# A change to a kernel

A Trainium2 kernel in raw Bass. Each change is traced through the code before it is run; then its result is given, and at the end why.

## The inputs

From the reference program:

~~~python
D_MODEL = 1024
BATCH = 1
SEQ = 512
DEPTH = 1
CHUNK = 64
CONV_CH = D_MODEL
CONV_WIDTH = 31
SG_WIDTH = D_MODEL
SG_HEADS = 8
SG_HEAD_DIM = SG_WIDTH // SG_HEADS
SG_BLOCK = 128
N_GROUPS = 4
EXPERTS_PER_GROUP = 8
N_EXPERTS = N_GROUPS * EXPERTS_PER_GROUP
TOP_K = 2
D_EXPERT = D_MODEL // 2
EXPERT_BLOCK = 256
IN_COLS = 2 * CONV_CH + 2 * SG_WIDTH + 2 * D_MODEL
EPS = 1e-6
N_HEADS_A = 8
HEAD_DIM_A = 64
N_IDX_HEADS = 16
IDX_DIM = 64
TOPK_MAX = 256
N_HEADS_B = 8
QK_NOPE_DIM = 64
QK_ROPE_DIM = 32
V_DIM_B = 64
Q_LORA = 384
KV_LORA = 256
D_MIX = N_HEADS_A * HEAD_DIM_A + N_HEADS_B * V_DIM_B
D_FF = 2816
ROPE_THETA = 10000.0
Q_BLOCK = 128
PROJ_SIZES = (
    N_HEADS_A * HEAD_DIM_A,
    HEAD_DIM_A,
    HEAD_DIM_A,
    N_IDX_HEADS * IDX_DIM,
    IDX_DIM,
    N_IDX_HEADS,
    Q_LORA,
    KV_LORA,
    QK_ROPE_DIM,
)
D_PROJ = sum(PROJ_SIZES)
_drawn_inputs = setup_inputs
def setup_inputs(seed=0):
    out = dict(first_inputs(seed))
    for name, value in second_inputs(seed + 1).items():
        if name != "x":
            out[name + "_2"] = value
    return out
def setup_inputs(seed=0):
    import zlib
    import numpy as np
    out = dict(_drawn_inputs(seed))
    spreads = {}
    factors = {'conv_ln_g': 2.897,
     'sg_ln_g': 3.708,
     'sg_ln_b': 3.307,
     'b_sg': 4.55,
     'b_router_group': 3.818,
     'b_router_expert': 4.312,
     'g_q_lat_2': 5.801,
     'g_kv_lat_2': 3.269,
     'g_ffn2_2': 3.158}
    for name, (base, spread) in spreads.items():
        noise = np.random.default_rng([zlib.crc32(name.encode()), seed]).standard_normal(out[name].shape)
        drawn = base * np.exp(spread * noise) if base else spread * noise
        out[name] = __import__('jax').numpy.asarray(drawn.astype(out[name].dtype))
    for name, factor in factors.items():
        out[name] = (out[name] * factor).astype(out[name].dtype)
    return out
~~~

## The kernel

This version passes the check below. Parts that the changes do not touch are left out, as marked.

~~~python
from contextlib import ExitStack
import numpy as np
import concourse.bass as bass
from concourse import mybir
P = 128
T = 512
TT = T // P
D = 1024
KT = D // P
EPS = 1e-6
CONV_W = 31
PAD = CONV_W - 1
# ... lines 13 to 30 left out
HA, HDA, HI, HB = 8, 64, 16, 8
NOPE, ROPE, VB = 64, 32, 64
QL, KVL = 384, 256
C_QA, C_KA, C_VA, C_QI = 0, 512, 576, 640
C_KI, C_WI, C_CQ, C_CKV, C_KR = 1664, 1728, 1744, 2128, 2384
TOPK = 128
RAW, SPLIT = 4, 2
WSLOTS = 3
CK, CN = 2, 512
# ... lines 40 to 54 left out
C_MIX, G_MIX, N_MIX = 138, 31, 5
C_MO, G_MO = 158, 36
ROWS_G = (G_WO, G_DN[0], G_MO, G_DN[1])
TURNED = (19, 32, 39)
K_ID, K_ONE, K_UP, K_RA, K_RB = 0, 128, 256, 384, 512
K_CB = 640
# ... lines 61 to 91 left out
    rope = ((p >= NOPE) & (p < NOPE + ROPE))[:, None]
# ... lines 93 to 95 left out
def program(nc, A, out):
    with ExitStack() as ctx:
# ... lines 98 to 118 left out
        with nc.sbuf_tensor("expert_down_third", [P, 2 * SPLIT * CK * CN], F32) as wd3_:
# ... lines 120 to 122 left out
        stat_mean = sb("stat_mean", T)
        stat_std = sb("stat_std", T)
        eps_col = eps_t[:, 0:1]
        sq_ = sb("sq", 2 * T)
        junk = sb("unused_squares", T)
        def tiles(t, n=T):
            return t[:, :].rearrange("p (k n) -> p k n", n=n)
        xT, sq = tiles(xT_), tiles(sq_)
# ... lines 131 to 133 left out
        ident, ones = const[:, K_ID:K_ID + P], const[:, K_ONE:K_ONE + P]
        at = {}
# ... lines 136 to 149 left out
        def col(name, k):
            o, n = at[name]
            return vec[:, o + k:o + k + 1]
# ... lines 153 to 156 left out
        AR = 25600
        with ExitStack() as c1:
            hhi_ = c1.enter_context(nc.sbuf_tensor("h_hi", [P, KT * T], F32R))
            hlo_ = c1.enter_context(nc.sbuf_tensor("h_lo", [P, KT * T], F32R))
            with nc.sbuf_tensor("arena1", [P, AR + 112], F32) as ar1:
# ... lines 162 to 176 left out
            with nc.sbuf_tensor("arena3", [P, AR], F32) as ar3:
                pass
        with nc.sbuf_tensor("expert_input", [P, 2 * KT * T], F32) as hx_:
            pass
        hhi, hlo = tiles(hhi_), tiles(hlo_)
# ... lines 182 to 217 left out
        psum = ctx.enter_context(nc.psum_tensor("psum", [P, 8, T], F32))
# ... lines 219 to 230 left out
        evac = [sem("psum_group_read0"), sem("psum_group_read1")]
# ... lines 232 to 245 left out
        rsq_r = sem("rows_squared")
# ... lines 247 to 261 left out
        sq_r = sem("square_ready")
        sq_u = sem("square_summed")
# ... lines 264 to 266 left out
        std_r = sem("root_ready")
# ... lines 268 to 270 left out
        def seen(g):
            return g // 2 + 1 + sum(1 for g0 in TURNED if g0 <= g and g0 % 2 == g % 2)
        def group_read(eng, g):
            if g >= 0:
                eng.wait_ge(evac[g % 2], seen(g))
        chain = {"d": 0}
        def dlink(eng, ins):
            chain["d"] += 1
            ins.then_inc(dchain, 1)
            eng.wait_ge(dchain, chain["d"])
        cnt = dict.fromkeys(("sq_act", "sq_pe", "inverse"), 0)
        cnt["rsq"], cnt["rroot"], cnt["mean"] = 5 * TT, TT + 3, 3
        def square(eng, src, gain=1.0):
# ... lines 284 to 287 left out
        def squares(eng, src, tile_wait, n=KT, gain=None):
            for k in range(n):
                tile_wait(k)
                square(eng, src[:, k, :], 1.0 if gain is None else gain[:, k:k + 1])
        def sum_squares(eng, b, n=KT):
            for k in range(n):
                eng.wait_ge(sq_r, cnt["sq_pe"] + 1)
                eng.matmul(psum[:, b, :], ones, sq[:, cnt["sq_pe"] % 2, :], start=(k == 0),
                           stop=(k == n - 1)).then_inc(sq_u, 1)
                cnt["sq_pe"] += 1
        def root(eng, b, width=D):
            eng.wait_ge(sq_u, cnt["sq_act"])
            eng.activation(stat_std[:, :], psum[:, b, :], ACT.Sqrt, bias=eps_col, scale=1.0 / width).then_inc(std_r, 1)
        def inverse(eng):
            cnt["inverse"] += 1
            eng.wait_ge(std_r, cnt["inverse"])
            dlink(eng, eng.reciprocal(stat_std[:, :], stat_std[:, :]))
# ... lines 305 to 368 left out
        def load_chunk(eng, c, slot, src, second=None, n2=0):
            if not isinstance(c, int) or c >= RAW:
                eng.wait_ge(w_lo, c - RAW + 1)
            if second is None:
                eng.dma_start(raw[:, slot, :, :], src).then_inc(w_raw[slot], 16)
            else:
                eng.dma_start(raw[:, slot, :, 0:CN // 2], src).then_inc(w_raw[slot], 16)
                eng.dma_start(raw[:, slot, :, CN // 2:CN], second).then_inc(w_raw2[slot], 16)
        def split_hi(eng, c0, k, i=0, step=0, up=None):
            slot = (c0 + k) % RAW
            eng.wait_ge(w_raw[slot], 16 * ((c0 + k) // RAW + 1) + i * (16 * step // RAW))
            if up is not None:
                eng.wait_ge(w_raw2[slot], 16 * (up // RAW + 1) + i * (16 * step // RAW))
            if step or c0 + k >= SPLIT:
                eng.wait_ge(w_used, c0 + k - SPLIT + 1 + i * step)
            eng.activation(whi[:, (c0 + k) % SPLIT, :, :], raw[:, slot, :, :], ACT.Copy).then_inc(w_hi, 1)
        def split_lo(eng, c0, k, i=0, step=0):
            slot, s = (c0 + k) % RAW, (c0 + k) % SPLIT
            eng.wait_ge(w_hi, c0 + k + 1 + i * step)
            eng.tensor_tensor(wlo[:, s, :, :], raw[:, slot, :, :], whi[:, s, :, :].bitcast(F32),
                              ALU.subtract).then_inc(w_lo, 1)
# ... lines 390 to 393 left out
        def mul_chunk(eng, c0, k, g, kts, xh, xl, first, last, i=0, step=0):
            s = (c0 + k) % SPLIT
            eng.wait_ge(w_lo, c0 + k + 1 + i * step)
            for a in range(CK):
                for m in range(4):
                    f = slice(m * P, m * P + P)
                    mm = mm3(eng, bank(g, m), whi[:, s, a, f], wlo[:, s, a, f], xh[:, kts[a], :], xl[:, kts[a], :],
                             first and a == 0, last and a == CK - 1)
            mm.then_inc(w_used, 1)
# ... lines 403 to 407 left out
        def mul_groups(eng, c0, g0, n, xh, xl):
            pairs = n // 2
            for j in range(2 if g0 < 2 else 0):
                mul_group(eng, c0 + 4 * j, g0 + j, xh, xl)
            lo = 1 if g0 < 2 else 0
            if pairs - lo > 1:
                with eng.Fori(lo, pairs) as i:
                    for j in range(2):
                        mul_group(eng, c0 + 4 * j, g0 + j, xh, xl, i, 8)
            else:
                for q in range(lo, pairs):
                    for j in range(2):
                        mul_group(eng, c0 + 8 * q + 4 * j, g0 + 2 * q + j, xh, xl)
            if n % 2:
                mul_group(eng, c0 + 4 * (n - 1), g0 + n - 1, xh, xl)
# ... lines 423 to 431 left out
        def row(name, n):
            src = A[name]
            src = src.rearrange("o h q -> o (h q)") if len(src.shape) == 3 else src
# ... lines 435 to 437 left out
        def sp_vectors(sp):
            for name, (o, n) in at.items():
                src = A[name]
                src = src.rearrange("(k p) -> k p", p=P) if len(src.shape) == 1 else \
# ... lines 442 to 444 left out
        def sp_block1(sp):
# ... lines 446 to 448 left out
            def load_in(c):
                g, k = c // 4, c % 4
                rows = slice(2 * k, 2 * k + 2)
# ... lines 452 to 478 left out
            for c0, name in ((C_SGO, "w_sg_out"), (C_CVO, "w_conv_out"), (C_WO, "w_out")):
                wv = A[name].rearrange("o (k p) n -> p (o k) n", p=P)
# ... lines 481 to 645 left out
        def act_block1(act):
            def read_group(g):
                act.wait_ge(w_used, C_IN + 4 * g + 4)
                if g == 0:
                    act.wait_ge(vec_r, 2)
                if g < 4:
                    for m in range(2):
                        ins = act.activation(sig[:, 2 * g + m, :], bank(g, m), ACT.Sigmoid, bias=col("b_in", 8 + 2 * g + m))
                    ins.then_inc(sig_r, 1)
                    return
                if g == 8:
                    act.wait_ge(xb_out, 16)
                if g == 10:
                    act.wait_ge(sv_r, HEADS_SG)
                for m in range(4):
                    ins = act.activation(goal[g][:, 4 * (g % 2) + m, :], bank(g, m), kinds[g],
                                         bias=col("b_in", order[g] // P + m))
                ins.then_inc(evac[g % 2], 1)
            def first_taps(g):
                group_read(act, g)
                act.wait_ge(pad_r, 1)
                for c in (2 * g, 2 * g + 1):
                    act.activation(conv[:, c, :], a_pad[:, c, 0:T], ACT.Identity, bias=col("conv_b", c),
                                   scale=conv_w[:, c, 0:1]).then_inc(conv_0, 1)
# ... lines 670 to 697 left out
            def conv_act(k):
                act.wait_ge(rows_t, 2 * KT + k + 1)
                act.activation(conv[:, k, :], psum[:, k, :], ACT.Silu, bias=col("conv_ln_b", k),
                               scale=col("conv_ln_g", k)).then_inc(c_r, 1)
# ... lines 702 to 774 left out
        def dve_block1(dve):
# ... lines 776 to 796 left out
            def read_glu(g):
                dve.wait_ge(w_used, C_IN + 4 * g + 4)
                dve.wait_ge(sig_r, g + 1)
                for m in range(2):
                    k = 2 * g + m
                    ins = dve.scalar_tensor_tensor(out=a_pad[:, k, PAD:APW], in0=bank(g, 2 + m), scalar=col("b_in", k),
# ... lines 803 to 846 left out
            def read_gated(g, name, gate_):
                dve.wait_ge(w_used, 4 * g + 4)
                for m in range(4):
                    k = 4 * (g % 2) + m
                    ins = dve.scalar_tensor_tensor(out=gate_[:, k, :], in0=bank(g, m), scalar=col(name, k),
# ... lines 852 to 922 left out
        def residual_rows(dve, stage, half, used, scale=None, ts=range(TT)):
            g = ROWS_G[stage] + half
            for t in ts:
# ... lines 926 to 929 left out
                rows = rows_tok[:, t, half * HALF:half * HALF + HALF]
                if scale is None:
                    ins = dve.tensor_tensor(rows, bank(g, t), rows, ALU.add)
                else:
                    ins = dve.scalar_tensor_tensor(out=rows, in0=bank(g, t), scalar=scale, in1=rows, op0=ALU.mult,
# ... lines 935 to 984 left out
        def expert_rows(name, e, k):
            src = A[name].rearrange("o e (h p k) n -> (o e) p h k n", p=P, k=k)
# ... lines 987 to 994 left out
        def sp_router(sp):
            wv = A["w_router_group"].rearrange("o (k p) e -> p (o k) e", p=P)
            we = A["w_router_expert"].rearrange("o (k p) e -> p (o k) e", p=P)
            with nc.allow_non_contiguous_dma(reason="router weights"):
                sp.dma_start(wr[:, :, 0:GROUPS], wv).then_inc(wr_in, 16)
# ... lines 1000 to 1152 left out
        def act_moe(act):
            for t in range(TT):
                x1_ready(act, 1, t)
                act.wait_ge(rsq_r, 4 * TT + t)
                act.activation(junk[:, :], x1_tok[:, t, HALF:D], ACT.Square, accum_out=stat(R_B, t)).then_inc(rsq_r, 1)
            for k in (4, 6):
                act.wait_ge(rows_t, 3 * KT + k + 1)
                act.wait_ge(lg_u, k - 3)
                act.activation(xt_part[k % 4], psum[:, k - 3, :], ACT.Copy).then_inc(xt_a, 1)
            act.wait_ge(mean_r, 3)
            act.activation(stat(R_SUM), stat(R_SUM), ACT.Sqrt, bias=eps_col, scale=1.0 / D).then_inc(rroot_r, 1)
            act.wait_ge(moe["scale"], 1)
            for t in range(TT):
                act.activation(h_tok[:, t, :], x1_tok[:, t, :], ACT.Identity, scale=token_scale[:, t, :]).then_inc(
# ... lines 1167 to 1184 left out
        def dve_moe(dve):
# ... lines 1186 to 1199 left out
            dve.wait_ge(rsq_r, 5 * TT)
            dve.tensor_tensor(stat(R_SUM), stat(R_A), stat(R_B), ALU.add).then_inc(mean_r, 1)
            dve.wait_ge(rroot_r, TT + 3)
            dve.reciprocal(token_scale.rearrange("p t o -> p (t o)"), stat(R_SUM)).then_inc(moe["scale"], 1)
# ... lines 1204 to 1217 left out
            dve.wait_ge(moe["scale"], 1)
# ... lines 1219 to 1268 left out
            for j in range(TOP):
                ins = dve.tensor_tensor(
# ... lines 1271 to 1333 left out
        def pool_moe(pool):
# ... lines 1335 to 1338 left out
            def gather(n, b):
# ... lines 1340 to 1343 left out
                first = isinstance(n, int) and n < 3
                pool.wait_ge(idx_r, 2 + n if first else 2 * n - 1)
# ... lines 1346 to 1430 left out
        def act_ffn(act, j):
# ... lines 1432 to 1440 left out
            if j == 0:
# ... lines 1442 to 1448 left out
                act.wait_ge(rsq_r, cnt["rsq"])
                act.activation(stat(X_INV), stat(X_SQ), ACT.Sqrt, bias=eps_col, scale=1.0 / D).then_inc(rroot_r, 1)
# ... lines 1451 to 1457 left out
                act.wait_ge(rsq_r, cnt["rsq"])
                act.activation(stat(V_INV), stat(V_SQ), ACT.Sqrt, bias=eps_col, scale=1.0 / D).then_inc(rroot_r, 1)
# ... lines 1460 to 1482 left out
        def dve_ffn(dve, j):
# ... lines 1484 to 1487 left out
            def products(g, i=0):
# ... lines 1489 to 1492 left out
                dve.tensor_tensor(gated[:, g % 2, :, :], gated[:, g % 2, :, :], psum[:, b:b + 2, :],
                                  ALU.mult).then_inc(evac[g % 2], 1)
# ... lines 1495 to 1497 left out
            def products_hi(g, i=0):
                dve.wait_ge(evac[g % 2], seen(G_UP[j] + g) + i)
# ... lines 1500 to 1515 left out
            if j == 0:
# ... lines 1517 to 1528 left out
                dve.wait_ge(rsq_r, 6 * TT)
# ... lines 1530 to 1555 left out
            if j == 0:
                dve.wait_ge(rsq_r, 7 * TT)
            for n in range(SPLIT, 2 * N_UP):
                split_lo(dve, C_DN[j], n)
                if n == N_UP:
                    residual_rows(dve, 1 + 2 * j, 0, C_DN[j] + N_UP, 0.5)
                if n == N_UP + 3:
                    mean_of_first(dve, 8 * TT if j == 0 else 12 * TT)
                    if j == 0:
                        turned_low(dve, 5, 4, gain_of("g_mix_2"), range(4))
            if j == 0:
# ... lines 1567 to 1573 stand in the diff
        kv_cols = [sem(f"mix_columns_in{k}") for k in range(4)]
        qa = tiles(ar3[:, 0:2048])
        mixb = tiles(ar3[:, 2048:6144])
        KA, KI, KV, CKV, CQ = 0, 1, 2, 3, 5
        kz = tiles(ar3[:, 6144:8192])
        w_uq = ar3[:, 8192:10496].rearrange("p (k n) -> p k n", k=3)
        w_uk = ar3[:, 10496:11520].rearrange("p (k n) -> p k n", k=2)
        w_uv = ar3[:, 11520:12544].rearrange("p (k n) -> p k n", k=2)
        kB = tiles(ar3[:, 12544:16640])
        vB = tiles(ar3[:, 16640:18688])
        qi = tiles(ar3[:, 18688:22784])
        qB = qi
        sc_at = {1: 22784, 2: 23040, 3: 23424}
        sc = {b: ar3[:, o:o + P * (b + 1)] for b, o in sc_at.items()}
        pr = tiles(ar3[:, 23936:25472])
        p_buf = [pr[:, 0, :], pr[:, 1, :], pr[:, 2, :], mixb[:, KI, :]] + [mixb[:, CQ + k, :] for k in range(3)]
        pT_buf = [sq[:, 0, :], sq[:, 1, :], mixb[:, CKV, :], mixb[:, CKV + 1, :]]
        NP, NT = len(p_buf), len(pT_buf)
        neg_max, p_sum, p_inv = (stat_mean[:, o:o + NP] for o in (32, 48, 64))
        wi_tok = ar3[:, 25472:25536].rearrange("p (t h) -> p t h", h=HI)
        kv_tok = ar3[:, 2048:2560].rearrange("p (t f) -> p t f", f=P)
        best = stat_mean[:, 0:24].rearrange("p (b e) -> p b e", e=8)
        ropes = [(mixb[:, KI, :], "A", (2, 3)), (mixb[:, KA, :], "A", (0, 1)), (mixb[:, KV, :], "B", None)]
        ropes += [(qi[:, k, :], "A", None) for k in range(8)] + [(qa[:, k, :], "A", None) for k in range(4)]
        R_KI, R_KA, R_KV, R_QI, R_QA = 1, 2, 3, 3, 11
        rot_of = {"A": const[:, K_RA:K_RA + P], "B": const[:, K_RB:K_RB + P]}
# ... lines 1600 to 1629 stand in the diff
            sp.wait_ge(w_used, C_MIX)
            sp.dma_start(w_uq, A["w_uq_2"].rearrange("o (k p) n -> p (o k) n", p=P)).then_inc(mx["w_uq_in"], 16)
            wkv = A["w_ukv_2"].rearrange("o (k p) (h f) -> (o k) p h f", p=P, f=P)
            for k in range(2):
# ... lines 1634 to 1639 stand in the diff
                    load_chunk(sp, C_MO + 4 * g + k, (C_MO + k) % RAW, wo[:, 2 * k:2 * k + 2, CN * g:CN * g + CN])
        def scores(pe, u):
            kind, h, b = units[u]
            S = P * (b + 1)
# ... lines 1644 to 1649 stand in the diff
            if u >= 2:
                pe.wait_ge(at_["max"], u - 1)
# ... lines 1652 to 1658 stand in the diff
                return at_["p_pool"], u // 2 + 1
            return (at_["p_act"], u // 2 + 1) if u < NB else (at_["p_dve"], (u - NB) // 2 + 1)
        def turn_p(pe, u):
            b = units[u][2]
            s, n = p_done(u)
# ... lines 1664 to 1666 left out
            for t in range(b + 1):
                mm = pe.transpose(psum[:, 2 + u % 2, t * P:t * P + P], p_buf[u % NP][:, t * P:t * P + P], ident)
            mm.then_inc(at_["p_t"], 1)
        def weigh(pe, u):
            kind, h, b = units[u]
            if u == NB:
                pe.wait_ge(mx["lo"], 1)
            pe.wait_ge(at_["p_t_in"], u + 2)
            for t in range(b + 1):
                for j in range(2):
                    o = j * 64
                    lhs = vB[:, t, (h + j) * VB:(h + j + 1) * VB] if kind == "B" else kv_tok[:, t, 0:HDA]
                    mm = pe.matmul(psum[o:o + 64, 4 + h // 2, b * P:b * P + P], lhs, pT_buf[(u + j) % NT][:, t * P:t * P + P],
                                   start=(t == 0), stop=(t == b))
# ... lines 1681 to 1712 stand in the diff
                    pe.wait_ge(mx["q_rot_read"], h - 1)
                pe.matmul(psum[0:HQ, 6 + h % 2, :], const[0:HQ, K_RB:K_RB + HQ], qB[0:HQ, h, :], start=True,
                          stop=True).then_inc(mx["q_rot"], 1)
            for h in range(HB):
                if h >= 2:
                    pe.wait_ge(mx["q_raw"], h - 1)
                for k in range(3):
                    mm = pe.matmul(psum[0:HQ, 4 + h % 2, :], w_uq[:, k, h * HQ:h * HQ + HQ], mixb[:, CQ + k, :],
                                   start=(k == 0), stop=(k == 2))
                mm.then_inc(mx["q"], 1)
# ... lines 1723 to 1744 stand in the diff
                    weigh(pe, u - 7)
            pe.wait_ge(mx["lo"], 2)
            for half in range(2):
                group_read(pe, G_MO + half - 2)
                for k in range(4):
                    mul_rows(pe, C_MO + 4 * half + k, G_MO + half, (2 * k, 2 * k + 1), ohi, olo, k == 0, k == 3)
                    if half == 1 and k == 0:
# ... lines 1752 to 1794 stand in the diff
                act.activation(kB[0:NOPE, h, :], psum[half, h // 2, :], ACT.Copy).then_inc(mx["k_nope_in"], 1)
# ... lines 1796 to 1801 stand in the diff
                act.activation(p_buf[u % NP][:, 0:P * (b + 1)], p_buf[u % NP][:, 0:P * (b + 1)], ACT.Exp,
                               bias=neg_max[:, u % NP:u % NP + 1], scale=-1.0, accum_out=p_sum[:, u % NP:u % NP + 1]).then_inc(
                    at_["exp"], 1)
            def divide(u):
                act.wait_ge(at_["inverse"], u + 1)
                part = p_buf[u % NP][:, 0:P * (units[u][2] + 1)]
                act.activation(part, part, ACT.Identity, scale=p_inv[:, u % NP:u % NP + 1]).then_inc(at_["p_act"], 1)
            def p_t(u):
                b = units[u][2]
# ... lines 1811 to 1813 left out
                act.activation(pT_buf[u % NT][:, 0:P * (b + 1)], psum[:, 2 + u % 2, 0:P * (b + 1)], ACT.Copy).then_inc(
                    at_["p_t_in"], 1)
            def high(n, k):
                act.wait_ge(at_["out"], n)
                act.activation(ohi_[:, k * T:(k + 4) * T], psum[:, 4:8, :].rearrange("p b n -> p (b n)"),
                               ACT.Copy).then_inc(mx["hi"], 1)
            for u in range(len(units) + 5):
# ... lines 1821 to 1824 left out
                if u % 2 == 0 and 4 <= u < NB + 4:
                    divide(u - 3)
                if u == NB + 5:
                    high(NB, 4)
            high(len(units), 0)
            for k in range(SPLIT, 8):
                split_hi(act, C_MO, k)
                if k == 5:
                    square_half(act, 2, 0, range(TT))
# ... lines 1834 to 1840 stand in the diff
                dve.tensor_tensor(tiles(dsts[g]), psum[:, b:b + 4, :],
                                  stat_std[:, :].unsqueeze(1).to_broadcast([P, 4, T]), ALU.mult).then_inc(
                    evac[(G_MIX + g) % 2], 1)
            split_lo(dve, C_MIX, 1)
            invert_roots(dve, 2 * TT + 5, 2)
            split_lo(dve, C_MIX, 2)
            turned_low(dve, 5, 0, gain_of("g_mix_2"), range(4, KT))
            split_lo(dve, C_MIX, 3)
# ... lines 1849 to 1904 stand in the diff
                for b in (1, 2, 3):
                    dve.max(best[:, b - 1, :], sc[b]).then_inc(mx["best"], 1)
                for b in (1, 2, 3):
                    dve.wait_ge(mx["best"], 3 * r + b)
                    dve.match_replace(sc[b], best[:, b - 1, :], sc[b], MARK).then_inc(mx["marked"], 1)
                dve.wait_ge(mx["marked"], 3 * r + 3)
                if r == ROUNDS - 1:
                    for b in (1, 2, 3):
                        dlink(dve, dve.tensor_scalar(sc[b], sc[b], MARK, NEG, ALU.not_equal, ALU.mult))
# ... lines 1914 to 1919 left out
            choose_to(EARLY)
            for h in range(HB):
# ... lines 1922 to 1924 left out
                dve.tensor_tensor(pr[pe_rows, h % 3, :], psum[pe_rows, 6 + h % 2, :], sin_of["B"][pe_rows],
                                  ALU.mult).then_inc(mx["q_rot_read"], 1)
                dve.wait_ge(mx["q_rot_read"], h + 1)
                dve.wait_ge(mx["q_cos"], h + 1)
# ... lines 1929 to 1934 stand in the diff
                S = P * (b + 1)
                if kind == "B":
                    bias, scale = const[:, K_CB + 384 - P * b:K_CB + 512], float(HQ) ** -0.5
                else:
                    bias, scale = triangle if b == 0 else sc[b], float(HDA) ** -0.5
# ... lines 1940 to 1942 left out
                dve.tensor_tensor_reduce(out=p_buf[u % NP][:, 0:S], in0=psum[:, u % 2, 0:S], in1=bias, op0=ALU.add,
                                         op1=ALU.min, scale=-scale, scalar=-FAR,
                                         accum_out=neg_max[:, u % NP:u % NP + 1]).then_inc(at_["max"], 1)
            def low(k, n):
                dve.wait_ge(mx["hi"], n)
                part = slice(k * T, (k + 4) * T)
                dve.tensor_tensor(olo_[:, part], psum[:, 4:8, :].rearrange("p b n -> p (b n)"), ohi_[:, part].bitcast(F32),
                                  ALU.subtract).then_inc(mx["lo"], 1)
            def invert(u):
                dve.wait_ge(at_["exp"], u + 1)
                dve.reciprocal(p_inv[:, u % NP:u % NP + 1], p_sum[:, u % NP:u % NP + 1]).then_inc(at_["inverse"], 1)
            def divide(u):
                dve.wait_ge(at_["inverse"], u + 1)
                part = p_buf[u % NP][:, 0:P * (units[u][2] + 1)]
                dve.tensor_scalar(part, part, p_inv[:, u % NP:u % NP + 1], None, ALU.mult).then_inc(at_["p_dve"], 1)
# ... lines 1958 to 1969 left out
            for k in range(SPLIT, 8):
                split_lo(dve, C_MO, k)
                if k == 4:
                    residual_rows(dve, 2, 0, C_MO + 4)
                if k == 6:
                    mean_of_first(dve, 10 * TT)
                    turned_low(dve, 6, 0, gain_of("g_ffn2_2"), range(4))
            split_lo(dve, C_UP[1], 0)
            residual_rows(dve, 2, 1, C_MO + 8)
# ... lines 1979 to 1994 stand in the diff
                pool.wait_ge(mx["q_rot"], h + 1)
# ... lines 1996 to 2001 stand in the diff
                p_u = p_buf[u % NP][:, 0:P * (b + 1)]
                pool.tensor_scalar(p_u, p_u, p_inv[:, u % NP:u % NP + 1], None, ALU.mult).then_inc(at_["p_pool"], 1)
        o_in = sem("out_rows_ready")
        stored = sem("out_stored")
        out_tok = ar3[:, 0:4096].rearrange("p (t d) -> p t d", d=D)
# ... lines 2007 to 2014 left out
        def act_last(act):
# ... lines 2016 to 2018 left out
            for t in range(TT):
                square_half(act, 3, 1, (t,))
                act.wait_ge(rsq_r, cnt["rsq"])
                act.activation(stat(X_SQ, t), stat(R_B, t), ACT.Sqrt, bias=stat(R_SUM, t), scale=1.0 / D).then_inc(rroot_r, 1)
# ... lines 2023 to 2038 left out
        def _(sp):
# ... lines 2040 to 2045 left out
        def _(pool):
# ... lines 2047 to 2050 left out
        def _(pe):
# ... lines 2052 to 2057 left out
        def _(act):
# ... lines 2059 to 2064 left out
        def _(dve):
# ... lines 2066 to 2092 left out
~~~

## The check

Each version is built for the chip and then run in the instruction-level simulator with its race detector on. The run must end, and the outputs must be finite and agree with the reference within bounds. A version can fail by a data race, a semaphore race, a deadlock, NaN or inf, wrong values, a read of memory that it has not written, or a refusal by the build. The simulator fills memory that was never written with NaN and refuses most reads of bytes that still belong to an earlier tile. The race detector takes semaphore waits and drains, with what follows from them, as order. Queue order serves between TensorE's matmuls and transposes, except in the row-tile case below; on another engine it does not order a compute instruction's write after an earlier compute instruction's read, whatever the distance. It also counts as data races, when nothing orders them, two engines on one PSUM bank and 32-partition quadrant, reads included; two matmuls from different row tiles of one tiling mode into one bank and quadrant; and two Pool instructions in which different Q7 cores both read or both write the same 16 partitions, the cores being counted from each operand's start partition. A wait on an engine's compute instruction covers its earlier compute instructions. Most reads of SBUF or PSUM bytes last written under another tensor's name are refused, padding included.

## Change 1, to the kernel above

~~~diff
--- before.py
+++ after.py
@@ -1567,7 +1567,7 @@
                 split_lo(dve, C_MIX, 0)
                 residual_rows(dve, 1, 1, C_DN[0] + 2 * N_UP, 0.5)
         mx = {n: sem("mix_" + n) for n in (
-            "w_uq_in", "w_ukv_in", "k_zero", "rot", "rot_read", "cos", "rope", "kv_t", "kv_tok", "idx", "relu", "acc",
+            "w_uq_in", "w_ukv_in", "rot", "rot_read", "cos", "rope", "kv_t", "kv_tok", "idx", "relu", "acc",
             "lat", "q", "q_raw", "q_rot", "q_rot_read", "q_cos", "q_rope", "k_nope", "k_nope_in", "k_pe", "v", "v_in",
             "best", "marked", "hi", "lo")}
         at_ = {n: sem("att_" + n) for n in ("score", "max", "exp", "inverse", "p_pool", "p_act", "p_dve", "p_t", "p_t_in", "out")}
@@ -1600,30 +1600,43 @@
         cos_of = {"A": const[:, K_CA:K_CA + T], "B": const[:, K_CBT:K_CBT + T]}
         sin_of = {"A": const[:, K_SA:K_SA + T], "B": const[:, K_SB:K_SB + T]}
         HQ = NOPE + ROPE
+        def cos_at(r):
+            return cosb[:, r % 3, :] if r < R_QA else ropes[r][0]
         pe_rows = slice(NOPE, HQ)
-        idx_units = [(h, b) for h in range(HI) for b in (3, 2, 1)]
+        rot_bank = [4, 5, 6] + [0, 1, 2, 3] + [4, 5, 6, 7] + [0, 1, 2, 3]
+        rot_group = [0] * 3 + [1] * 4 + [2] * 4 + [4] * 4
+        cosb = tiles(ar3[:, 17152:18688])
+        lat_sq = [sq[:, 0, :], sq[:, 1, :]] + [cosb[:, k, :] for k in range(3)]
+        lat_root = [junk[:, :], stat_mean[:, :]]
+        relu_at = {3: 0, 2: 1024, 1: 1792}
+        def relu_of(q, b):
+            o = 12544 + 2304 * (q % 2) + relu_at[b]
+            return ar3[:, o:o + 2 * P * (b + 1)].rearrange("p (j n) -> p j n", j=2)
+        idx_pairs = [(q, b) for q in range(HI // 2) for b in (3, 2, 1)]
+        phase_of = [0] * 3 + [4] * 3 + [0] * 2
+        idx_after = {9: (0,), 10: (1, 2), 13: (3,), 14: (4, 5), 16: (6, 7)}
+        N_IDX = len(idx_pairs)
         units = [("B", 2 * q + j, b) for q in range(HB // 2) for b in range(TT) for j in range(2)]
         units += [("A", h, b) for b in range(TT) for h in range(HA)]
         NB = HB * TT
         ROUNDS = TOPK // 8
-        LATE = 3
-        EARLY, MID = 3, 8
+        EARLY, MID, LATE = 5, 4, 7
         def sp_mix(sp):
             wv = A["w_in_2"].rearrange("o (k p) n -> p (o k) n", p=P)
             def cols(k, dst, src, n, s):
                 slot = (C_MIX + k) % RAW
                 sp.dma_start(raw[:, slot, :, dst:dst + n], wv[:, 2 * (k % 4):2 * (k % 4) + 2, src:src + n]).then_inc(s, 16)
-            for g, c in enumerate((C_QA, C_QI, C_QI + CN)):
+            with nc.allow_non_contiguous_dma(reason="narrow columns"):
                 for k in range(4):
-                    load_chunk(sp, C_MIX + 4 * g + k, (C_MIX + k) % RAW, wv[:, 2 * k:2 * k + 2, c:c + CN])
-            with nc.allow_non_contiguous_dma(reason="narrow columns"):
-                for k in range(12, 16):
                     sp.wait_ge(w_lo, C_MIX + k - RAW + 1)
                     cols(k, 0, C_KA, 64, w_raw[(C_MIX + k) % RAW])
                     for dst, src, n in ((64, C_KA, 64), (128, C_KI, 64), (192, C_KI, 64), (256, C_VA, 64),
                                         (320, C_KR, ROPE), (352, C_WI, HI), (368, C_WI, HI), (384, C_CKV, P)):
                         cols(k, dst, src, n, kv_cols[k % 4])
-            for k in range(16, 20):
+            for g, c in ((1, C_QI), (2, C_QI + CN)):
+                for k in range(4):
+                    load_chunk(sp, C_MIX + 4 * g + k, (C_MIX + k) % RAW, wv[:, 2 * k:2 * k + 2, c:c + CN])
+            for k in range(12, 16):
                 sp.wait_ge(w_lo, C_MIX + k - RAW + 1)
                 cols(k, 0, C_CKV + P, P, w_raw[(C_MIX + k) % RAW])
                 cols(k, P, C_CQ, QL, kv_cols[k % 4])
@@ -1634,6 +1647,8 @@
                 for part, o in ((w_uk, 0), (w_uv, NOPE)):
                     sp.dma_start(part[:, k, :].rearrange("p (h f) -> p h f", f=NOPE),
                                  wkv[k][:, :, o:o + NOPE]).then_inc(mx["w_ukv_in"], 16)
+            for k in range(4):
+                load_chunk(sp, C_MIX + 16 + k, (C_MIX + k) % RAW, wv[:, 2 * k:2 * k + 2, C_QA:C_QA + CN])
             wo = A["w_out_2"].rearrange("o (k p) n -> p (o k) n", p=P)
             for g in range(2):
                 for k in range(4):
@@ -1644,6 +1659,7 @@
             if u == 0:
                 pe.wait_ge(mx["v_in"], TT)
                 pe.wait_ge(mx["q_rot_read"], HB)
+                pe.wait_ge(mx["rot_read"], len(ropes))
                 pe.wait_ge(mx["k_pe"], HB)
             if kind == "B" and b == 0:
                 pe.wait_ge(mx["q_rope"], h + 1)
@@ -1652,7 +1668,8 @@
             if kind == "B":
                 lhs, rhs = qB[0:HQ, h, b * P:b * P + P], kB[0:HQ, h, 0:S]
             else:
-                lhs, rhs = qa[:, h // 2, b * P:b * P + P], kz[:, h % 2, 0:S]
+                rows = slice(HDA * (h % 2), HDA * (h % 2) + HDA)
+                lhs, rhs = qa[rows, h // 2, b * P:b * P + P], kz[rows, h % 2, 0:S]
             pe.matmul(psum[:, u % 2, 0:S], lhs, rhs, start=True, stop=True).then_inc(at_["score"], 1)
         def p_done(u):
             if u % 2 == 0:
@@ -1681,32 +1698,76 @@
             mm.then_inc(at_["out"], 2)
         def pe_mix(pe):
             first_group(pe, C_MIX, G_MIX, 5, lambda: group_read(pe, G_DN[0] + 1), 2)
-            mul_groups(pe, C_MIX + 4, G_MIX + 1, N_MIX - 1, hhi, hlo)
-            for g in range(N_MIX):
-                group_read(pe, G_MIX + g)
-            for r, (src, kind, _) in enumerate(ropes):
-                if r >= 4:
-                    pe.wait_ge(mx["rot_read"], r - 3)
-                pe.matmul(psum[:, r % 4, :], rot_of[kind], src, start=True, stop=True).then_inc(mx["rot"], 1)
-            pe.wait_ge(mx["rope"], R_KV)
+            def rotate_rows(rs):
+                group_read(pe, G_MIX + rot_group[rs[0]])
+                for r in rs:
+                    src, kind, _ = ropes[r]
+                    pe.matmul(psum[:, rot_bank[r], :], rot_of[kind], src, start=True, stop=True).then_inc(mx["rot"], 1)
+            def turn_kv():
+                pe.wait_ge(mx["rope"], R_KV)
+                for t in range(TT):
+                    mm = pe.transpose(psum[:, 7, t * P:t * P + P], mixb[:, KV, t * P:t * P + P], ident)
+                mm.then_inc(mx["kv_t"], 1)
+            def index_pair(p):
+                q, b = idx_pairs[p]
+                S = P * (b + 1)
+                if b == 3:
+                    pe.wait_ge(mx["rope"], R_QI + q + 1)
+                    pe.wait_ge(mx["rot_read"], R_QI + (4 if q < 3 else 8))
+                    if q == 6:
+                        group_read(pe, G_MIX + 3)
+                if p >= 2:
+                    pe.wait_ge(mx["relu"], p - 1)
+                for j in range(2):
+                    rows = slice(64 * j, 64 * j + 64)
+                    pe.matmul(psum[:, phase_of[q] + 2 * (p % 2) + j, 0:S], qi[rows, q, b * P:b * P + P],
+                              kz[rows, 2 + j, 0:S], start=True, stop=True).then_inc(mx["idx"], 1)
+            def sum_latents():
+                pe.wait_ge(mx["relu"], N_IDX)
+                for k in range(5):
+                    pe.wait_ge(sq_r, k + 1)
+                    mm = pe.matmul(psum[:, k // 3, :], ones, lat_sq[k], start=(k in (0, 3)), stop=(k in (2, 4)))
+                    if k in (2, 4):
+                        mm.then_inc(sq_u, 1)
+            for c in range(4, 4 * N_MIX):
+                g, k = G_MIX + c // 4, c % 4
+                if k == 0:
+                    pe.wait_ge(evac[g % 2], seen(g) - 1)
+                if c == 8:
+                    pe.wait_ge(mx["rot_read"], R_KV)
+                    pe.wait_ge(mx["kv_tok"], 2)
+                if c == 12:
+                    pe.wait_ge(mx["relu"], 9)
+                if c == 16:
+                    pe.wait_ge(mx["relu"], 18)
+                mul_chunk(pe, C_MIX + 4 * (c // 4), k, g, (2 * k, 2 * k + 1), hhi, hlo, k == 0, k == 3)
+                if c == 4:
+                    rotate_rows(range(0, 3))
+                if c == 6:
+                    turn_kv()
+                if c == 8:
+                    rotate_rows(range(3, 7))
+                if c == 12:
+                    rotate_rows(range(7, 11))
+                for q in idx_after.get(c, ()):
+                    for p in range(3 * q, 3 * q + 3):
+                        index_pair(p)
+                if c == 17:
+                    sum_latents()
+            pe.wait_ge(mx["w_ukv_in"], 64)
+            pe.wait_ge(mx["lat"], 5)
+            for q in range(HB // 2):
+                for k in range(2):
+                    mm = pe.matmul(psum[:, q, :], w_uk[:, k, q * P:q * P + P], mixb[:, CKV + k, :], start=(k == 0), stop=(k == 1))
+                mm.then_inc(mx["k_nope"], 1)
             for t in range(TT):
-                mm = pe.transpose(psum[:, 4, t * P:t * P + P], mixb[:, KV, t * P:t * P + P], ident)
-            mm.then_inc(mx["kv_t"], 1)
-            sum_squares(pe, 5, 3)
-            sum_squares(pe, 6, 2)
-            pe.wait_ge(mx["rot_read"], len(ropes))
-            pe.wait_ge(mx["k_zero"], 4)
-            for v_, (h, b) in enumerate(idx_units):
-                S = P * (b + 1)
-                if b == 3 and h % 2 == 0:
-                    pe.wait_ge(mx["rope"], R_QI + h // 2 + 1)
-                if v_ >= 4:
-                    pe.wait_ge(mx["relu"], v_ - 3)
-                pe.matmul(psum[:, v_ % 4, 0:S], qi[:, h // 2, b * P:b * P + P], kz[:, 2 + h % 2, 0:S], start=True,
-                          stop=True).then_inc(mx["idx"], 1)
+                pe.wait_ge(mx["k_nope_in"], 2 * t + 2)
+                for k in range(2):
+                    mm = pe.matmul(psum[:, t, :], mixb[:, CKV + k, t * P:t * P + P], w_uv[:, k, :], start=(k == 0),
+                                   stop=(k == 1))
+                mm.then_inc(mx["v"], 1)
             pe.wait_ge(mx["w_uq_in"], 16)
-            pe.wait_ge(mx["lat"], 3)
-            pe.wait_ge(mx["kv_tok"], 2)
+            group_read(pe, G_MIX + 4)
             def rotate(h):
                 pe.wait_ge(mx["q_raw"], h + 1)
                 if h >= 2:
@@ -1723,22 +1784,14 @@
                 if h:
                     rotate(h - 1)
             rotate(HB - 1)
-            pe.wait_ge(mx["w_ukv_in"], 64)
-            pe.wait_ge(mx["lat"], 5)
-            pe.wait_ge(mx["relu"], len(idx_units))
-            for q in range(HB // 2):
-                for k in range(2):
-                    mm = pe.matmul(psum[:, q, :], w_uk[:, k, q * P:q * P + P], mixb[:, CKV + k, :], start=(k == 0), stop=(k == 1))
-                mm.then_inc(mx["k_nope"], 1)
-            for t in range(TT):
-                pe.wait_ge(mx["k_nope_in"], 2 * t + 2)
-                for k in range(2):
-                    mm = pe.matmul(psum[:, t, :], mixb[:, CKV + k, t * P:t * P + P], w_uv[:, k, :], start=(k == 0),
-                                   stop=(k == 1))
-                mm.then_inc(mx["v"], 1)
+            pe.wait_ge(mx["v_in"], TT)
+            rotate_rows(range(11, 15))
             for u in range(len(units) + 6):
-                if u < len(units):
+                if u < NB:
                     scores(pe, u)
+                elif u < len(units) and u % 2 == 0:
+                    scores(pe, u)
+                    scores(pe, u + 1)
                 if 5 <= u < len(units) + 5:
                     turn_p(pe, u - 5)
                 if u >= 7 and u % 2 == 1:
@@ -1752,43 +1805,58 @@
                         group_read(pe, G_MO)
                         turn_half(pe, 0, 0)
         def act_mix(act):
-            split_hi(act, C_MIX, 0)
+            def mix_hi(k):
+                if k < 4 or 12 <= k < 16:
+                    act.wait_ge(kv_cols[k % 4], 16 * 8 if k < 4 else 16 * 9)
+                split_hi(act, C_MIX, k)
+            mix_hi(0)
             square_half(act, 1, 1, range(TT - 1))
-            split_hi(act, C_MIX, 1)
+            mix_hi(1)
             square_half(act, 1, 1, (TT - 1,))
             root_of_halves(act, 4)
-            split_hi(act, C_MIX, 2)
+            mix_hi(2)
             turned_high(act, 5, 0, gain_of("g_mix_2"), range(4, KT))
             for k in range(3, 6):
-                split_hi(act, C_MIX, k)
-            for k in range(6, 20):
-                if k >= 12:
-                    act.wait_ge(kv_cols[k % 4], 16 * 8 if k < 16 else 16 * 9)
-                split_hi(act, C_MIX, k)
-            for k in range(SPLIT):
-                split_hi(act, C_MO, k)
-            group_read(act, G_MIX + N_MIX - 1)
-            squares(act, mixb[:, CQ:CQ + 3, :], lambda k: None, 3)
-            root(act, 5, QL)
-            act.wait_ge(mx["kv_t"], 1)
-            act.wait_ge(mx["rope"], R_KA)
-            kv_ps = psum[:, 4, :].rearrange("p (t f) -> p t f", f=P)
-            act.activation(kv_tok, kv_ps, ACT.Copy).then_inc(mx["kv_tok"], 1)
-            act.activation(wi_tok, kv_ps[:, :, HQ:HQ + HI], ACT.Copy, scale=float(HI * 64) ** -0.5).then_inc(
-                mx["kv_tok"], 1)
-            squares(act, mixb[:, CKV:CKV + 2, :], lambda k: None, 2)
-            act.wait_ge(mx["lat"], 3)
-            root(act, 6, KVL)
-            act.wait_ge(mx["rope"], len(ropes))
-            for v_, (h, b) in enumerate(idx_units):
-                act.wait_ge(mx["idx"], v_ + 1)
-                if v_ >= 3:
-                    act.wait_ge(mx["acc"], v_ - 2)
-                S = P * (b + 1)
-                act.activation(pr[:, v_ % 3, 0:S], psum[:, v_ % 4, 0:S], ACT.Relu).then_inc(mx["relu"], 1)
-            for h in range(HB):
-                act.wait_ge(mx["q"], h + 1)
-                act.activation(qB[0:HQ, h, :], psum[0:HQ, 4 + h % 2, :], ACT.Copy).then_inc(mx["q_raw"], 1)
+                mix_hi(k)
+            def rows_of_kv():
+                act.wait_ge(mx["kv_t"], 1)
+                act.wait_ge(mx["rope"], R_KA)
+                kv_ps = psum[:, 7, :].rearrange("p (t f) -> p t f", f=P)
+                act.activation(kv_tok, kv_ps, ACT.Copy).then_inc(mx["kv_tok"], 1)
+                act.activation(wi_tok, kv_ps[:, :, HQ:HQ + HI], ACT.Copy, scale=float(HI * 64) ** -0.5).then_inc(
+                    mx["kv_tok"], 1)
+            def relu_pair(p):
+                q, b = idx_pairs[p]
+                act.wait_ge(mx["idx"], 2 * p + 2)
+                if q >= 2:
+                    act.wait_ge(mx["acc"], 6 * (q - 1))
+                o = phase_of[q] + 2 * (p % 2)
+                act.activation(relu_of(q, b), psum[:, o:o + 2, 0:P * (b + 1)], ACT.Relu).then_inc(mx["relu"], 1)
+            def square_latents():
+                group_read(act, G_MIX + 3)
+                act.wait_ge(mx["rope"], R_QA)
+                for k in range(5):
+                    act.activation(lat_sq[k], mixb[:, (CQ + k) if k < 3 else (CKV + k - 3), :], ACT.Square).then_inc(sq_r, 1)
+            def root_latents():
+                act.wait_ge(rsq_r, cnt["rsq"])
+                for n, width in enumerate((QL, KVL)):
+                    act.wait_ge(sq_u, n + 1)
+                    act.activation(lat_root[n], psum[:, n, :], ACT.Sqrt, bias=eps_col, scale=1.0 / width).then_inc(std_r, 1)
+            for c in range(4, 20):
+                if c + 2 < 20:
+                    mix_hi(c + 2)
+                else:
+                    split_hi(act, C_MO, c - 18)
+                if c == 6:
+                    rows_of_kv()
+                for q in idx_after.get(c, ()):
+                    for p in range(3 * q, 3 * q + 3):
+                        relu_pair(p)
+                if c == 15:
+                    square_latents()
+                if c == 17:
+                    root_latents()
+            act.wait_ge(mx["acc"], 2 * N_IDX)
             for h in range(HB):
                 act.wait_ge(mx["k_nope"], h // 2 + 1)
                 half = slice(h % 2 * NOPE, h % 2 * NOPE + NOPE)
@@ -1796,6 +1864,9 @@
             for t in range(TT):
                 act.wait_ge(mx["v"], t + 1)
                 act.activation(vB[:, t, :], psum[:, t, :], ACT.Copy).then_inc(mx["v_in"], 1)
+            for h in range(HB):
+                act.wait_ge(mx["q"], h + 1)
+                act.activation(qB[0:HQ, h, :], psum[0:HQ, 4 + h % 2, :], ACT.Copy).then_inc(mx["q_raw"], 1)
             def exp(u):
                 b = units[u][2]
                 act.wait_ge(at_["max"], u + 1)
@@ -1834,7 +1905,7 @@
                 if k == 6:
                     turned_high(act, 6, 0, gain_of("g_ffn2_2"), range(4))
         def dve_mix(dve):
-            dsts = [ar3[:, 0:2048], ar3[:, 18688:20736], ar3[:, 20736:22784], ar3[:, 2048:4096], ar3[:, 4096:6144]]
+            dsts = [ar3[:, 2048:4096], ar3[:, 18688:20736], ar3[:, 20736:22784], ar3[:, 4096:6144], ar3[:, 0:2048]]
             def read_group(g):
                 dve.wait_ge(w_used, C_MIX + 4 * g + 4)
                 b = 4 * ((G_MIX + g) % 2)
@@ -1849,56 +1920,71 @@
             spread_read(dve, 2, 0)
             split_lo(dve, C_MIX, 4)
             split_lo(dve, C_MIX, 5)
-            for g in range(1, N_MIX):
-                read_group(g - 1)
-                for k in range(4 * g + 2, min(4 * g + 6, 20)):
-                    split_lo(dve, C_MIX, k)
-            read_group(N_MIX - 1)
-            for g in range(N_MIX):
-                group_read(dve, G_MIX + g)
             def sine(r):
                 kind = ropes[r][1]
                 dve.wait_ge(mx["rot"], r + 1)
                 if r >= 3:
                     dve.wait_ge(mx["rope"], r - 2)
-                dve.tensor_tensor(pr[:, r % 3, :], psum[:, r % 4, :], sin_of[kind], ALU.mult).then_inc(mx["rot_read"], 1)
+                dve.tensor_tensor(pr[:, r % 3, :], psum[:, rot_bank[r], :], sin_of[kind], ALU.mult).then_inc(
+                    mx["rot_read"], 1)
             def rotated(r):
                 src, kind, halves = ropes[r]
                 dve.wait_ge(mx["rot_read"], r + 1)
                 dve.wait_ge(mx["cos"], r + 1)
                 if halves is None:
-                    dve.tensor_tensor(src, src, pr[:, r % 3, :], ALU.add).then_inc(mx["rope"], 1)
+                    dve.tensor_tensor(src, cos_at(r), pr[:, r % 3, :], ALU.add).then_inc(mx["rope"], 1)
                 else:
-                    dve.tensor_tensor(kz[0:64, halves[0], :], src[0:64], pr[0:64, r % 3, :], ALU.add)
-                    dve.tensor_tensor(kz[64:P, halves[1], :], src[64:P], pr[64:P, r % 3, :], ALU.add).then_inc(
+                    dve.tensor_tensor(kz[0:64, halves[0], :], cos_at(r)[0:64], pr[0:64, r % 3, :], ALU.add)
+                    dve.tensor_tensor(kz[64:P, halves[1], :], cos_at(r)[64:P], pr[64:P, r % 3, :], ALU.add).then_inc(
                         mx["rope"], 1)
-            for r in range(len(ropes) + 1):
-                if r < len(ropes):
-                    sine(r)
-                if r:
-                    rotated(r - 1)
-            for k in range(SPLIT):
-                split_lo(dve, C_MO, k)
-            inverse(dve)
-            for k in range(3):
-                dve.scalar_tensor_tensor(out=mixb[:, CQ + k, :], in0=mixb[:, CQ + k, :], scalar=col("g_q_lat_2", k),
-                                         in1=stat_std[:, :], op0=ALU.mult, op1=ALU.mult).then_inc(mx["lat"], 1)
-            inverse(dve)
-            for k in range(2):
-                dve.scalar_tensor_tensor(out=mixb[:, CKV + k, :], in0=mixb[:, CKV + k, :], scalar=col("g_kv_lat_2", k),
-                                         in1=stat_std[:, :], op0=ALU.mult, op1=ALU.mult).then_inc(mx["lat"], 1)
-            dve.wait_ge(mx["kv_tok"], 2)
-            for v_, (h, b) in enumerate(idx_units):
-                dve.wait_ge(mx["relu"], v_ + 1)
-                part, w = pr[:, v_ % 3, 0:P * (b + 1)], wi_tok[:, b, h:h + 1]
-                if h == 0:
-                    dve.tensor_scalar(sc[b], part, w, None, ALU.mult).then_inc(mx["acc"], 1)
-                else:
-                    dve.wait_ge(mx["acc"], v_ - 2)
-                    dve.scalar_tensor_tensor(out=sc[b], in0=part, scalar=w, in1=sc[b], op0=ALU.mult,
-                                             op1=ALU.add).then_inc(mx["acc"], 1)
+            def rope(rs):
+                for r in range(rs[0], rs[-1] + 2):
+                    if r <= rs[-1]:
+                        sine(r)
+                    if r > rs[0]:
+                        rotated(r - 1)
+            def accumulate(q):
+                if q == 0:
+                    dve.wait_ge(mx["kv_tok"], 2)
+                for j in range(2):
+                    for i, b in enumerate((3, 2, 1)):
+                        dve.wait_ge(mx["relu"], 3 * q + i + 1)
+                        part, w = relu_of(q, b)[:, j, :], wi_tok[:, b, 2 * q + j:2 * q + j + 1]
+                        if q == 0 and j == 0:
+                            dve.tensor_scalar(sc[b], part, w, None, ALU.mult).then_inc(mx["acc"], 1)
+                        else:
+                            dve.wait_ge(mx["acc"], 6 * q + 3 * j + i - 2)
+                            dve.scalar_tensor_tensor(out=sc[b], in0=part, scalar=w, in1=sc[b], op0=ALU.mult,
+                                                     op1=ALU.add).then_inc(mx["acc"], 1)
+            def latents():
+                group_read(dve, G_MIX + 3)
+                for n, (name, first, k_n) in enumerate((("g_q_lat_2", CQ, 3), ("g_kv_lat_2", CKV, 2))):
+                    dve.wait_ge(std_r, n + 1)
+                    dlink(dve, dve.reciprocal(lat_root[n], lat_root[n]))
+                    for k in range(k_n):
+                        dve.scalar_tensor_tensor(out=mixb[:, first + k, :], in0=mixb[:, first + k, :], scalar=col(name, k),
+                                                 in1=lat_root[n], op0=ALU.mult, op1=ALU.mult).then_inc(mx["lat"], 1)
+            for c in range(3, 20):
+                if c >= 4:
+                    if c + 2 < 20:
+                        split_lo(dve, C_MIX, c + 2)
+                    else:
+                        split_lo(dve, C_MO, c - 18)
+                if c % 4 == 3:
+                    read_group(c // 4)
+                if c == 4:
+                    rope(range(0, 3))
+                if c == 8:
+                    rope(range(3, 7))
+                if c == 12:
+                    rope(range(7, 11))
+                for q in idx_after.get(c, ()):
+                    accumulate(q)
+                if c == 17:
+                    latents()
             triangle = const[:, K_CB + 384:K_CB + 512]
-            dve.wait_ge(mx["acc"], len(idx_units))
+            dve.wait_ge(mx["acc"], 2 * N_IDX)
+            dve.wait_ge(mx["lat"], 5)
             for b in (1, 2, 3):
                 dlink(dve, dve.tensor_tensor(sc[b][:, b * P:b * P + P], sc[b][:, b * P:b * P + P], triangle, ALU.add))
             def choose(r):
@@ -1929,6 +2015,8 @@
                 dve.tensor_tensor(qB[pe_rows, h, :], qB[pe_rows, h, :], pr[pe_rows, h % 3, :], ALU.add).then_inc(
                     mx["q_rope"], 1)
                 choose_to(EARLY + (h + 1) * MID // HB)
+            rope(range(11, 15))
+            dve.wait_ge(mx["rope"], len(ropes))
             dve.wait_ge(mx["q_rope"], HB)
             def softmax_in(u):
                 kind, h, b = units[u]
@@ -1979,16 +2067,12 @@
         def pool_mix(pool):
             pool.wait_ge(tables_in, 48)
             pool.wait_ge(w_used, C_MIX)
-            for n in range(4):
-                if n:
-                    pool.wait_ge(mx["k_zero"], n)
-                pool.memset(kz[64:P, n, :] if n % 2 == 0 else kz[0:64, n, :], 0.0).then_inc(mx["k_zero"], 1)
-            pool.wait_ge(mx["k_zero"], 4)
-            for r, (src, kind, _) in enumerate(ropes):
-                pool.wait_ge(mx["rot"], r + 1)
-                pool.tensor_tensor(src, src, cos_of[kind], ALU.mult).then_inc(mx["cos"], 1)
-            pool.wait_ge(mx["rope"], R_KV)
-            pool.wait_ge(mx["cos"], len(ropes))
+            for r in range(R_QA):
+                group_read(pool, G_MIX + rot_group[r])
+                if r >= 3:
+                    pool.wait_ge(mx["rope"], r - 2)
+                pool.tensor_tensor(cos_at(r), ropes[r][0], cos_of[ropes[r][1]], ALU.mult).then_inc(mx["cos"], 1)
+            pool.wait_ge(mx["acc"], 2 * N_IDX)
             for h in range(HB):
                 pool.tensor_copy(kB[pe_rows, h, :], mixb[pe_rows, KV, :]).then_inc(mx["k_pe"], 1)
             for h in range(HB):
@@ -1996,6 +2080,9 @@
                 pool.tensor_tensor(qB[pe_rows, h, :], qB[pe_rows, h, :], cos_of["B"][pe_rows], ALU.mult).then_inc(
                     mx["q_cos"], 1)
             pool.wait_ge(mx["q_cos"], HB)
+            for r in range(R_QA, len(ropes)):
+                pool.wait_ge(mx["rot"], r + 1)
+                pool.tensor_tensor(cos_at(r), ropes[r][0], cos_of[ropes[r][1]], ALU.mult).then_inc(mx["cos"], 1)
             for u in range(0, len(units), 2):
                 b = units[u][2]
                 pool.wait_ge(at_["inverse"], u + 1)
~~~

### Trace

1. Hunks in order.
- `mx`: drops `k_zero`.
- Constants: `cos_at`, `rot_bank`, `rot_group`, `cosb` (17152:18688), `lat_sq`, `lat_root` (`junk`, `stat_mean`), `relu_of` (two 2304-wide halves from 12544), `idx_pairs`, `phase_of`, `idx_after`; EARLY/MID/LATE become 5/4/7.
- `sp_mix`: narrow columns first, QI at chunks 4 to 11, CKV/CQ at 12 to 15, QA last after the latent weights.
- `scores`: waits `rot_read` 15; A units use 64-row operands.
- `pe_mix`: rotations, `turn_kv`, index pairs and latent sums sit among chunks 4 to 19; k_nope and v precede q; A scores go in pairs.
- `act_mix`, `dve_mix`, `pool_mix`: matching interleave; zeroing removed.

2. Loads. Chunk k<4 makes one DMA on `w_raw` and eight on `kv_cols`; `mix_hi` waits 16*8. For 12 to 15 one more arrives, 16*9. The second use waits `w_lo` of chunk k-4, so the counts never mix. Columns 0 to 511 are filled in both: 384+128, and 128+384. Slot (138+k)%4 agrees with 138+4g+k. Destinations: group 0 to 2048:4096 (KA, KI, KV, CKV), group 3 to 4096:6144 (CKV+1, CQ..CQ+2), group 4 to `qa`. Names match.

3. Group banks. G_MIX=31, so groups 0,2,4 use banks 4-7 and 1,3 use 0-3. `seen(32)-1`=17 (TURNED holds 32), `seen(33)-1`=17=seen(31), `seen(34)-1`=18=seen(32), `seen(35)-1`=18=seen(33). Each waits for the bank's last evacuation or turn.

4. Do side matmuls hit a live bank?
- c=4: r 0-2 in banks 4-6 after `group_read(31)`; kv turn in 7. c=8 waits `rot_read` 3 and `kv_tok` 2.
- c=8: r 3-6 in 0-3 after `group_read(32)`; pairs q 0-2 use 0-3 after `rot_read` 7; c=12 waits relu 9.
- c=12: r 7-10 in 4-7; q 3-5 wait `rot_read` 11; c=16 waits relu 18.
- c=16: q 6,7 in 0-3 after `group_read(34)`; the latent sums wait relu 24.
- k_nope waits `lat` 5, after both square roots have read banks 0,1; q waits `group_read(35)`; r 11-14 wait `v_in` 4; scores wait `rot_read` 15. No bank overlaps.

5. Row tiles. Pairs write `phase+2*(p%2)+j` from rows 64*j, so rows 0-63 always go to even banks and 64-127 to odd. A units have u%2=h%2, the same split. Can a count be met out of order, as in `act.wait_ge(mx["idx"], 2 * p + 2)`? The Trainium skill (TensorE: Matmul & The Clock Gate) says concurrent row-tiled matmuls complete in program order, so the second increment belongs to j=1 of pair p. Reuse waits `relu` p-1, meaning pair p-2 is read.

6. Removed zeros. `kz[0:64,2]` and `kz[64:P,3]` come from KI; `[0:64,0]` and `[64:P,1]` from KA. Index reads `kz[rows,2+j]`, scores `kz[rows,h%2]`: exactly the written halves. The unwritten halves have no reader left.

7. `cosb` and `pr` rings. Pool r>=3 waits `rope` r-2, so r-3 has been summed; DVE's sine waits the same. `lat_sq` 2-4 overlay `cosb`; `act.wait_ge(mx["rope"], R_QA)` comes after all eleven sums. `vB` later overlays it, after `v` from PE, which follows `sum_latents`.
At r=11-14, is an unfinished read of `pr` by the q rotation overwritten? Slot 2 (h=5) and slot 0 (h=6) are covered by the wait `q_rot_read` 8 on a later DVE instruction. Slot 1 (h=7) is rewritten by sine(13); its own wait `rope` 11 is already met. But `rotated(11)` stands before it and waits `rot_read` 12, whose instruction follows the h=7 sum. Covered.

8. Relu buffers: 1024+768+512=2304, twice, 12544 to 17152, meeting `cosb` exactly. Relu of q waits `acc` 6(q-1), which covers q-2. `acc` totals 8*6=48=2*N_IDX. The `sc` chain waits 6q+3j+i-2, three back, the same b. `kB` (12544:16640) is written by ACT and Pool only after `acc` 48.

9. `kv_tok` lies on the KA tile. ACT waits `rope` 2; DVE's rope of KA waited its rotation and its cosine, so both readers are done. KV is rewritten only after `rot_read` 3 and `cos` 3; the turn waits `rope` 3.

10. Latents. `sq_r` 1-5, `sq_u` at k=2 and 4, `std_r` 1 and 2. These absolute counts need no earlier user; `cnt` starts at 0 and printed callers show none, though some lines are left out. `stat_mean` later holds `best`; DVE waits `lat` 5 first. `junk` follows `rsq_r`; its next ACT write comes after `k_nope`, for which PE waited `lat` 5. In-place products follow `std_r`, after ACT's squares, and `dlink` covers the reciprocals.

11. Deadlock walk.
- c=4: PE chunk 4 needs lo 4, made before the DVE loop; DVE split 6, then rope waits PE's rotation. Closed.
- c=6: ACT hi 8 needs chunk 6 used; PE issues chunk 6, then the turn; ACT copies it; PE c=8 goes on.
- c=9: ACT hi 11 needs chunk 9; PE pair 2 waits relu 1, issued after hi 11. Relu of q=2 at c=10 needs acc 6, produced by DVE at c=9.
- c=15: DVE split 17 needs hi 17, needing chunk 15; then `read_group(3)` releases ACT's squares.
- c=17: ACT hi 19 needs chunk 17, before PE's sum; DVE split 19, then latents.
- c=18: C_MO=158=C_MIX+20, so the chunk counts continue.
- Tail: PE k_nope, v, q; ACT in that order; Pool k_pe, q_cos, then r 11-14. No cycle.

12. Paired A scores: `scores(u+1)` waits `max` u, i.e. softmax of u-1, while turns trail by five units. At u=36, score 37 needs softmax 35; u=37 weighs 30,31, giving out 32 for `high`; weigh(32) at 39 then waits `lo` 1. DVE's loop order is left out, but the printed parts show no need reaching past `turn_p(u-6)`.

13. Q rows and `qa`. ACT overwrites `qi` as `qB` after acc 48 and PE's q. A scores read `qa` after `max`, and DVE waited `rope` 15 before its first softmax. Pool's 64-based k_pe copies read KV, which a 0-based Pool instruction read at r=2; the acc 48 wait orders them, through DVE's `cos` waits. The q cosines' table reads are ordered alike.

14. Choose counts: 5 early, 4 mid, 7 left of 16. How LATE is used is left out; 5+4+7=16 fits ROUNDS, and no finding can rest on it.

15. Operands: `kz` sums keep both inputs on one quadrant; Pool touches no PSUM; the two-bank relu read is one ACT access over banks already counted. `mul_chunk` gets its arguments in signature order.

16. Weighing. No printed line yields a fault. The riskiest new access is sine(13) over `pr` slot 1, closed by `rotated(11)` waiting `rot_read` 12; next are the row-tiled pairs, closed by the bank parity. What remains is hidden use of LATE and of the square semaphores. The forecast is a pass.

Verdict before the run: it passes the check (chance of passing: 75 in 100).

### Result

The version passed the check. It also gave the right result on a Trainium2 chip.

## Why change 1 passed

A near version failed with a data race:

~~~text
RaceCondition: Serialization hazard (Pool instruction with Q7 core 0 reading SBUF partitions 64-79 then Pool instruction with Q7 core 4 reading SBUF partitions 64-79): the earlier instruction is Pool instruction #190 and engine Pool is only synchronized with Pool instructions through #187 when the current instruction issues; two Q7 cores both reading, or both writing, the same 16 SBUF partitions at the same time can corrupt data and hang the Pool engine (seen on trn2 hardware). Make the Pool engine wait for the earlier instruction's completion before it issues the current one.
Earlier instruction:
[cut]
~~~

From that version to this one:

~~~diff
--- before.py
+++ after.py
@@ -2017,4 +2017,5 @@
                 choose_to(EARLY + (h + 1) * MID // HB)
             rope(range(11, 15))
+            dve.wait_ge(mx["rope"], len(ropes))
             dve.wait_ge(mx["q_rope"], HB)
             def softmax_in(u):
@@ -2079,8 +2080,8 @@
                 pool.tensor_tensor(qB[pe_rows, h, :], qB[pe_rows, h, :], cos_of["B"][pe_rows], ALU.mult).then_inc(
                     mx["q_cos"], 1)
+            pool.wait_ge(mx["q_cos"], HB)
             for r in range(R_QA, len(ropes)):
                 pool.wait_ge(mx["rot"], r + 1)
                 pool.tensor_tensor(cos_at(r), ropes[r][0], cos_of[ropes[r][1]], ALU.mult).then_inc(mx["cos"], 1)
-            pool.wait_ge(mx["q_cos"], HB)
             for u in range(0, len(units), 2):
                 b = units[u][2]
~~~

The fragile place is the Pool queue where the four A-query rotations now follow the q cosines. `qB[pe_rows, h, :]` starts at partition 64, so Q7 core 0 reads 64-79. For r=11 to 14, `cos_at(r)` and `ropes[r][0]` are whole `qa` tiles starting at 0, so core 4 reads 64-79. The check's rule and the message forbid two cores reading the same 16 partitions unordered. `pool.wait_ge(mx["q_cos"], HB)` now stands before that loop and orders all eight cosines first.

The near version placed that wait after the loop. Its remaining wait on `rot` 12 gives less: PE's `rotate(7)` waited `q_rot_read` 6, whose h=5 product follows DVE's wait for `q_cos` 5. That covers cosines h=0 to 4, leaving three open. The message's gap from #187 to #190 is also three, so #190 is likely the h=7 cosine and the later one r=11; the cut message does not name them.

The other differing line, `dve.wait_ge(mx["rope"], len(ropes))`, orders `rotated(13)` and `rotated(14)`, which read `pr` slots 1 and 2, before the softmax overwrites them as `p_buf`. Of the A-query rotations, score 0 waits only for `rot_read` 15, which those two sums follow in DVE's queue. What its absence alone would give is not run.

The trace in hindsight. Step 13 came nearest: it used the `rope` 15 wait and checked the entry from 0-based Pool work into the 64-based copies and cosines through `acc` 48. It did not check the way back, from the cosines to r=11, where the near version broke; `q_cos` 8 is the line that closes it. Step 16 ranked `pr` slot 1 as riskiest instead.

Steps 10, 12 and 14 leaned on left-out lines for the absolute square counts, DVE's loop order and LATE; the simulator pass settles those doubts for the check. The row-tile parity of step 5 holds on recount.

To carry over. When Pool work is reordered so that a partition-64 operand precedes a partition-0 one and different Q7 cores both read or both write the same 16 partitions, check that a Pool wait that implies the earlier instruction's completion, directly or through another engine, or an explicit Pool drain stands between them, in both directions of the change of start.
